# A change to a kernel

A Trainium2 kernel in Tile. Each change is traced through the code before it is run; then its result is given, and at the end why.

## The inputs

From the reference program:

~~~python
D_MODEL = 1024
BATCH = 1
SEQ = 1024
DEPTH = 1
CTX_LEN = 256
GRID_W = 64
D_CONV = 1024
CONV_W = 3
N_HEADS = 8
DK = 64
DV = 128
D_MLSTM = N_HEADS * DV
D_FF = 4 * D_MODEL
CHUNK = 128
N_DIR = 2
N_BRANCH = 2
EPS = 1e-6
STATE_SPLITS = (N_HEADS * DK, D_MLSTM, N_DIR * N_HEADS, N_DIR * N_HEADS)
REST_SPLITS = (N_HEADS * DK, D_MLSTM, D_CONV, D_CONV, D_CONV, N_BRANCH * D_MODEL)
COL_SPLITS = STATE_SPLITS + REST_SPLITS
D_IN = sum(COL_SPLITS)
N_STATE_COLS = sum(STATE_SPLITS)
COL_OFFSETS = tuple(np.cumsum(COL_SPLITS)[:-1].tolist())
STATE_OFFSETS = tuple(np.cumsum(STATE_SPLITS)[:-1].tolist())
F_GATE_OFFSET = N_HEADS * DK + D_MLSTM + N_DIR * N_HEADS
kernel_name = "hybrid_conv_mlstm_prefix_dit"
_drawn_inputs = setup_inputs
def setup_inputs(seed: int = 0) -> dict:
    key = jax.random.key(seed)
    ks = jax.random.split(key, 20)
    def nrm(k, shape, s):
        return jax.random.normal(k, shape, jnp.float32) * s
    b_in = nrm(ks[7], (DEPTH, D_IN), 0.02)
    b_in = b_in.at[:, F_GATE_OFFSET:F_GATE_OFFSET + N_DIR * N_HEADS].add(
        jnp.tile(jnp.linspace(3.0, 6.0, N_HEADS), N_DIR))
    return {
        "x": nrm(ks[0], (BATCH, SEQ, D_MODEL), 1.0),
        "c": nrm(ks[1], (BATCH, D_MODEL), 1.0),
        "ctx": nrm(ks[2], (BATCH, CTX_LEN, D_MODEL), 1.0),
        "c_ctx": nrm(ks[3], (D_MODEL,), 1.0),
        "w_mod": nrm(ks[4], (DEPTH, D_MODEL, 6 * D_MODEL), 0.5 * D_MODEL ** -0.5),
        "b_mod": nrm(ks[5], (DEPTH, 6 * D_MODEL), 0.02),
        "norm1_w": 1.0 + nrm(ks[6], (DEPTH, D_MODEL), 0.02),
        "w_in": nrm(ks[8], (DEPTH, D_MODEL, D_IN), D_MODEL ** -0.5),
        "b_in": b_in,
        "conv_w": nrm(ks[9], (DEPTH, CONV_W, D_CONV), 0.5),
        "mlstm_norm_w": 1.0 + nrm(ks[10], (DEPTH, D_MLSTM), 0.02),
        "w_conv_out": nrm(ks[11], (DEPTH, D_CONV, D_MODEL), D_CONV ** -0.5),
        "w_mlstm_out": nrm(ks[12], (DEPTH, D_MLSTM, D_MODEL), D_MLSTM ** -0.5),
        "w_out": nrm(ks[13], (DEPTH, D_MODEL, D_MODEL), D_MODEL ** -0.5),
        "norm2_w": 1.0 + nrm(ks[14], (DEPTH, D_MODEL), 0.02),
        "w_ff1": nrm(ks[15], (DEPTH, D_MODEL, D_FF), D_MODEL ** -0.5),
        "w_ff2": nrm(ks[16], (DEPTH, D_FF, D_MODEL), D_FF ** -0.5),
        "final_norm_w": 1.0 + nrm(ks[17], (D_MODEL,), 0.02),
    }
def setup_inputs(seed=0):
    import zlib
    import numpy as np
    out = dict(_drawn_inputs(seed))
    spreads = {}
    factors = {'ctx': 24.792,
     'c_ctx': 27.344,
     'norm1_w': 6.798,
     'mlstm_norm_w': 64.0,
     'norm2_w': 48.784,
     'final_norm_w': 8.045,
     'w_mlstm_out': 3.082}
    for name, (base, spread) in spreads.items():
        noise = np.random.default_rng([zlib.crc32(name.encode()), seed]).standard_normal(out[name].shape)
        drawn = base * np.exp(spread * noise) if base else spread * noise
        out[name] = __import__('jax').numpy.asarray(drawn.astype(out[name].dtype))
    for name, factor in factors.items():
        out[name] = (out[name] * factor).astype(out[name].dtype)
    return out
~~~

## The kernel

This version passes the check below. Parts that the changes do not touch are left out, as marked.

~~~python
from contextlib import ExitStack
import concourse.bass as bass
import concourse.tile as tile
from concourse import mybir
from concourse._compat import with_exitstack
F32 = mybir.dt.float32
F32R = mybir.dt.float32r
AF = mybir.ActivationFunctionType
ALU = mybir.AluOpType
PSUM = bass.MemoryType.PSUM
P = 128
D = 1024
KT = 8
T = 1024
TT = 8
NCTX = 2
H = 8
NF = 32
EPS = 1e-6
NPG = 38
NPG2 = 3
U_K, U_Q, U_O, U_X, U_GC, U_GB, U_MA, U_MB = 0, 4, 8, 16, 24, 32, 40, 48
# ... lines 23 to 29 stand in the diff
CST = {}
_off = 0
for _name, _n in (("ident", 128), ("mask", 256), ("ones", 128), ("ident2", 128), ("flip", 128), ("dsel", 128), ("t2", 64), ("e", 16), ("selh", 8), ("selht", 128), ("comb", 2)):
    if _name == "ident2":
        NCST0 = _off
    CST[_name] = (_off, _n)
    _off += _n
NCST = _off
@with_exitstack
def tile_block(ctx: ExitStack, tc: tile.TileContext, x, cx, w_mod, w_v0, w_v, w_unit, w_conv, w_mls, w_o, w_f1, w_f2, cols_d, rows_d, cst_d, out):
    nc = tc.nc
    V, A, G, PE, SY = nc.vector, nc.scalar, nc.gpsimd, nc.tensor, nc.sync
# ... lines 42 to 47 stand in the diff
        return f"{s}_{uid[0]}"
    def page(shape, dt=F32, name="pg"):
        return pg.tile(shape, dt, tag="pg", name=nm(name))
    def half(name):
        return ws.tile([P, 512], F32, tag="half", name=nm(name), bufs=4)
    cols = cpool.tile([P, NCOL], F32, name="cols")
    cst0 = cpool.tile([P, NCST0], F32, name="cst0")
    cst1 = page([P, NCST - NCST0], name="cst1")
    def col(name, i=0, n=1):
        o = COLS[name][0] + i
        return cols[:, o : o + n]
    def C(name):
        o, n = CST[name]
        if o < NCST0:
            return cst0[:, o : o + n]
        return cst1[:, o - NCST0 : o - NCST0 + n]
    ident, flip = C("ident"), C("flip")
    mask = C("mask").rearrange("p (d t) -> p d t", d=2)
    def split(src, hi, lo, eng_hi=None, eng_lo=None):
        if eng_hi is V:
            V.tensor_copy(hi, src)
        else:
            A.activation(hi, src, AF.Copy)
        (eng_lo or G).tensor_tensor(lo, src, hi.bitcast(F32), op=ALU.subtract)
# ... lines 72 to 78 stand in the diff
        return hi, lo
    pumps = []
    def pump(n=1):
        for _ in range(n):
            while pumps:
                try:
                    next(pumps[0])
                    break
                except StopIteration:
                    pumps.pop(0)
# ... lines 89 to 95 stand in the diff
    psm = ps_es.enter_context(tc.tile_pool(name="psm", bufs=1, space=PSUM))
    def bank(tag="g"):
        if tag == "g":
            return psg.tile([P, 512], F32, tag="g", name=nm("psg"))
        return psm.tile([P, 512], F32, tag=tag, name=nm("ps" + tag), bufs=2 if tag == "m" else 1)
    sig = cpool.tile([P, 16], F32, name="sig")
    A.activation(sig, col("c2", 0, 16), AF.Sigmoid)
    sil = cpool.tile([P, 8, 2], F32, name="sil")
    V.tensor_tensor(sil, col("c2", 0, 16).rearrange("p (v k) -> p k v", v=2), sig.rearrange("p (v k) -> p k v", v=2), op=ALU.mult)
    sil4 = cpool.tile([P, 8, 4], F32R, name="sil4")
    V.tensor_copy(sil4[:, :, 0:2], sil)
    V.tensor_tensor(sil4[:, :, 2:4], sil, sil4[:, :, 0:2].bitcast(F32), op=ALU.subtract)
    eps_c = cpool.tile([P, 1], F32, name="eps_c")
    V.memset(eps_c, EPS)
# ... lines 110 to 152 stand in the diff
        sd = ws.tile([P, 1], F32, tag="sd", name=nm("sd"))
        A.activation(sd, ss, AF.Sqrt, bias=eps_c, scale=1.0 / D)
# ... lines 155 to 197 stand in the diff
        for k in range(KT):
            wk = [w[0][:, k * P : (k + 1) * P], w[1][:, k * P : (k + 1) * P]]
            for i, (a, b) in enumerate(PASS):
                for hf in range(2):
                    PE.matmul(o[hf], wk[a], act[b][k][:, hf * 512 : hf * 512 + 512], start=k == 0 and i == 0, stop=k == KT - 1 and i == 2)
# ... lines 203 to 212 stand in the diff
    gzc = page([P, 2, 32], name="gzc")
    def proj_v(p):
        n = 288 if p == 0 else 256
        kper = 3 if p == 0 else 4
        wts = {}
        for i0 in range(0, KT, kper):
# ... lines 219 to 225 stand in the diff
            else:
                hi, lo = load_w(w_v[p - 1, :, i0 * 256 : (i0 + kn) * 256])
                hi = hi.rearrange("p (k n) -> p k n", n=256)
                lo = lo.rearrange("p (k n) -> p k n", n=256)
            for k in range(kn):
                wts[i0 + k] = (hi[:, k, :], lo[:, k, :])
# ... lines 232 to 238 stand in the diff
                if c < 8:
                    acts = [hT[i][k][:, c * P : (c + 1) * P] for i in range(2)]
                else:
                    cc = (k % 4) * 256 + (c - 8) * P
                    acts = [(hch, hcl)[i][k // 4][:, cc : cc + P] for i in range(2)]
                for i, (a, b) in enumerate(((0, 0), (0, 1), (1, 0))):
                    PE.matmul(o[:, :n], acts[a], wts[k][b], start=k == 0 and i == 0, stop=k == KT - 1 and i == 2)
            for hh in range(2):
                dst = va[hh][:, c, 0:128] if c < 8 else vc[hh][:, c - 8, 0:128]
                V.tensor_tensor(dst, o[:, hh * P : (hh + 1) * P], vb[:, p * 256 + hh * P : p * 256 + hh * P + P], op=ALU.add)
            if p == 0:
                dst = gz[:, c, :] if c < 8 else gzc[:, c - 8, :]
                V.tensor_tensor(dst, o[:, 256:288], gb, op=ALU.add)
# ... lines 252 to 260 stand in the diff
        o = bank()
        for k in range(KT):
            for i, (a, b) in enumerate(PASS):
                PE.matmul(o[:, :256], w[a][:, k * P : (k + 1) * P], (hch, hcl)[b][k // 4][:, cs_(k)], start=k == 0 and i == 0, stop=k == KT - 1 and i == 2)
# ... lines 265 to 273 stand in the diff
                    A.activation(
                        q2[hh][dd * 64 : dd * 64 + 64, hf * 512 : hf * 512 + 512], o[hf][hh * 64 : hh * 64 + 64, :],
                        AF.Identity, bias=col("unit_b", U_Q + p)[hh * 64 : hh * 64 + 64, :],
                    )
        return q2
    gt = {}
    for n_ in ("a", "nm", "wk", "gd"):
        gt[n_] = cpool.tile([P, 2, 8, 8], F32, name="gt_" + n_)
    wkc = cpool.tile([P, 2, 2, 8], F32, name="wkc")
    md = cpool.tile([P, 2, 8, 8], F32, name="md")
    def log_sig(f, lf, shape):
        n = shape
        t1, t2, t3 = [page([P, 512], name="ls")[: n[0], : n[1]] for _ in range(3)]
        V.tensor_scalar(t1, f, -1.0, None, op0=ALU.mult)
        V.tensor_tensor(t1, t1, f, op=ALU.min)
        A.activation(t1, t1, AF.Exp)
        V.tensor_scalar(t2, t1, 1.0, None, op0=ALU.add)
        V.tensor_scalar(t3, t2, -1.0, None, op0=ALU.add)
        V.tensor_tensor(t1, t1, t3, op=ALU.subtract)
        V.reciprocal(t3, t2)
        V.tensor_tensor(t1, t1, t3, op=ALU.mult)
        A.activation(t2, t2, AF.Ln)
        V.tensor_tensor(t1, t1, t2, op=ALU.add)
        V.scalar_tensor_tensor(lf, f, 0.0, t1, op0=ALU.min, op1=ALU.subtract)
    def gates():
        IF = cst1[:, 0:256]
        rc = {}
        for gi, n_ in ((0, "i"), (1, "f")):
            r = page([P, 2, 2, 128], name="rc" + n_)
            rc[n_] = r
            for c in range(2):
                for d in range(2):
                    o = bank("u")
                    PE.matmul(o[0:8, 0:256], gzc[:, c, gi * 16 + d * 8 : gi * 16 + d * 8 + 8], IF, start=True, stop=True)
                    V.tensor_copy(r[0:8, d, c if d == 0 else 1 - c, :], o[0:8, d * 128 : d * 128 + 128])
        ci = rc["i"].rearrange("p d c t -> p (d c t)")[0:8, :]
        cf = rc["f"].rearrange("p d c t -> p (d c t)")[0:8, :]
# ... lines 311 to 317 stand in the diff
        am = page([P, 512], name="am")[0:8, :]
        m0 = cpool.tile([P, 2], F32, name="m0")
        nmul = cpool.tile([P, 2], F32, name="nmul")
        for d in range(2):
            s_ = slice(d * 256, d * 256 + 256)
            V.tensor_tensor_scan(bsc[:, s_], lf[:, s_], zero[0:8, :], 0.0, op0=ALU.add, op1=ALU.add)
        V.tensor_tensor(ac, ci, bsc, op=ALU.subtract)
        for d in range(2):
            V.tensor_reduce(m0[0:8, d : d + 1], ac[:, d * 256 : d * 256 + 256], axis=mybir.AxisListType.X, op=ALU.max)
        V.tensor_scalar(m0[0:8, :], m0[0:8, :], 0.0, None, op0=ALU.max)
        V.tensor_scalar(nmul[0:8, :], m0[0:8, :], -1.0, None, op0=ALU.mult)
        V.tensor_tensor(m0[0:8, :], m0[0:8, :], bsc.rearrange("p (d t) -> p d t", d=2)[:, :, 255], op=ALU.add)
        for d in range(2):
            s_ = slice(d * 256, d * 256 + 256)
            A.activation(am[:, s_], ac[:, s_], AF.Exp, bias=nmul[0:8, d : d + 1])
        o = bank("u")
        for d in range(2):
            for j in range(2):
                c = j if d == 0 else 1 - j
                PE.matmul(o[:, (d * 2 + c) * 8 : (d * 2 + c) * 8 + 8], am[:, d * 256 + j * 128 : d * 256 + j * 128 + 128], ident[0:8, 0:8], start=True, stop=True)
# ... lines 338 to 340 left out
        o = bank("u")
# ... lines 342 to 358 left out
        rows = {}
        for gi, n_ in ((0, "i"), (1, "f")):
            g2 = small((2, 8, 8))
# ... lines 362 to 372 left out
        a_ = small((128,))
        V.tensor_tensor(a_, rows["i"], b_, op=ALU.subtract)
        at = small((128,))
# ... lines 376 to 396 left out
        V.tensor_reduce(mpr, sel, axis=mybir.AxisListType.X, op=ALU.add)
# ... lines 398 to 400 left out
        mu = small((128,))
        V.tensor_scalar(mu, at, mpr, None, op0=ALU.max)
        V.tensor_scalar(q4[:, 1], mu, -1.0, None, op0=ALU.mult)
        A.activation(q4[:, 2], a_, AF.Exp, bias=q4[:, 1, 127:128])
        V.tensor_tensor(b_, b_, mu, op=ALU.add)
        A.activation(q4[:, 3], b_, AF.Exp, scale=-1.0)
        dec = small((1,))
        A.activation(dec, mpr, AF.Exp, bias=q4[:, 1, 127:128])
# ... lines 409 to 411 left out
        tmp = small((4, 64))
# ... lines 413 to 430 left out
    for t_ in wqz:
        G.memset(t_, 0.0)
    def mlstm(p, va, vc, kT, kcT, q2):
# ... lines 434 to 436 left out
        for c in range(2):
            kt_ = bank("u")
            PE.transpose(kt_[:, 0:128], kcT[:, c * P : (c + 1) * P], ident)
            kw = wm.tile([P, 2, 2, 64], F32, tag="kw", name=nm("kw"))
# ... lines 441 to 444 left out
        for hh in range(2):
            for c in range(2):
                PE.matmul(uo[:, hh * 129 : hh * 129 + 129], kwc[c][:, hh].rearrange("p d k -> p (d k)"), vc[hh][:, c, :], start=c == 0, stop=c == 1)
        for hh in range(2):
# ... lines 449 to 452 left out
        for c in range(8):
            kt_ = bank("u")
            PE.transpose(kt_[:, 0:128], kT[:, c * P : (c + 1) * P], ident)
            kw = wm.tile([P, 2, 2, 64], F32, tag="kw", name=nm("kw"))
# ... lines 457 to 474 left out
        for c in range(8):
            for hh in range(2):
# ... lines 477 to 484 left out
                mv = mt[:, 128:384].rearrange("p (d t) -> p d t", d=2)
# ... lines 486 to 499 left out
                for d in range(2):
                    os_ = ot[:, d * 129 : d * 129 + 129]
                    PE.matmul(os_, sd[:, d], va[hh][:, c, :], start=True, stop=False)
                    PE.matmul(os_, wz[:, d, :], cs[hh][:, c, :], start=False, stop=True)
                o2 = ot[:, 0:258].rearrange("p (d v) -> p d v", d=2)
                dn = wm.tile([P, 2], F32, tag="dn", name=nm("dn"))
                A.activation(dn, o2[:, :, 128], AF.Abs)
                V.tensor_tensor(dn, dn, gt["gd"][:, :, c, h], op=ALU.max)
                rcp = wm.tile([P, 2], F32, tag="rcp", name=nm("rcp"))
                V.reciprocal(rcp, dn)
                n0 = wm.tile([P, 128], F32, tag="n0", name=nm("n0"))
                A.activation(n0, o2[:, 0, 0:128], AF.Copy, scale=rcp[:, 0:1])
                V.scalar_tensor_tensor(hs[hh][:, c, :], o2[:, 1, 0:128], rcp[:, 1:2], n0, op0=ALU.mult, op1=ALU.add)
                A.activation(n0, hs[hh][:, c, :], AF.Square, accum_out=ssq[hh][:, c : c + 1])
                yield
        for hh in range(2):
            h = 2 * p + hh
            A.activation(ssq[hh], ssq[hh], AF.Sqrt, bias=eps_c, scale=1.0 / 128)
            V.reciprocal(ssq[hh], ssq[hh])
            hT_ = hs[hh].rearrange("p c v -> p (c v)")
            for c0 in range(0, 8, 4):
                b = bank("u")
                for c in range(c0, c0 + 4):
                    A.activation(hs[hh][:, c, :], hs[hh][:, c, :], AF.Copy, scale=ssq[hh][:, c : c + 1])
                    PE.transpose(b[:, (c - c0) * P : (c - c0 + 1) * P], hs[hh][:, c, :], ident)
                A.activation(hT_[:, c0 * P : c0 * P + 512], b, AF.Copy, scale=col("mn", h))
                if c0:
# ... lines 527 to 537 stand in the diff
            f(o[hf], slice(hf * 512, hf * 512 + 512))
    Bh, Bl = [], []
    def o_unit(h):
        w = load_w(w_unit[U_O + h])
        o = gemm_unit(w, hT)
        while hsT[h] is None:
            pump(1)
        hi, lo = page([P, T], F32R, "Bh"), page([P, T], F32R, "Bl")
        def f(b, s):
            sg = half("sg")
            A.activation(sg, b, AF.Sigmoid, bias=col("unit_b", U_O + h))
            V.tensor_tensor(sg, sg, hsT[h][:, s], op=ALU.mult)
            split(sg, hi[:, s], lo[:, s], eng_lo=V)
        evac2(o, f)
        Bh.append(hi)
        Bl.append(lo)
    for h in range(H):
        o_unit(h)
    drain()
    B = (Bh, Bl)
    ps_es.close()
    psg = ctx.enter_context(tc.tile_pool(name="psg2", bufs=8, space=PSUM))
    pg2 = ctx.enter_context(tc.tile_pool(name="pg2", bufs=NPG2))
# ... lines 561 to 574 stand in the diff
        gated(w_mls, U_MB, B, n, lambda b, sg, s: V.tensor_tensor(t[:, s], b, sg, op=ALU.mult))
        t2.append(t)
    Ah, Al, Af = [], [], []
    def split_a():
        hi, lo = page([P, T], F32R, "Ah"), page([P, T], F32R, "Al")
        split(Af.pop(0), hi, lo)
        Ah.append(hi)
        Al.append(lo)
    for j in range(KT):
        w = load_w(w_unit[U_X + j])
        o = gemm_unit(w, hT)
# ... lines 586 to 592 stand in the diff
        av = a.rearrange("p (r t) -> p r t", t=64)
        uv = xin.rearrange("p (r t) -> p r t", t=64)
# ... lines 595 to 607 stand in the diff
            G.tensor_tensor(t2[n][:, s], t2[n][:, s], sg, op=ALU.add)
        gated(w_conv, U_MA, (Ah, Al), n, f)
    Mh, Ml = [], []
    for n in range(KT):
        hi, lo = page([P, T], F32R, "Mh"), page([P, T], F32R, "Ml")
# ... lines 613 to 679 stand in the diff
        for k in range(KT):
# ... lines 681 to 729 stand in the diff
        k, n = w.shape
        return np.ascontiguousarray(w.reshape(KT, P, n // P, P).transpose(2, 1, 0, 3).reshape(n // P, P, KT * P))
    def colv(v):
        return v.reshape(-1, P).T
    w_in, b_in = i["w_in"][0], i["b_in"][0]
    o = {}
    o["x"] = i["x"][0]
    o["cx"] = i["ctx"][0]
    o["w_mod"] = i["w_mod"][0]
    wv = w_in[:, 512:1536]
    v0 = np.concatenate([wv[:, 0:256], w_in[:, 1536:1568]], axis=1)
    o["w_v0"] = v0.reshape(KT, P, 288).transpose(1, 0, 2)
    o["w_v"] = wv[:, 256:].reshape(KT, P, 3, 256).transpose(2, 1, 0, 3).reshape(3, P, KT * 256)
    reg = [(0, 512), (1568, 512), (2080, 1024), (3104, 1024), (4128, 1024), (5152, 1024), (6176, 2048)]
    o["w_unit"] = units(np.concatenate([w_in[:, s : s + n] for s, n in reg], axis=1))
    o["w_conv"] = units(i["w_conv_out"][0])
    o["w_mls"] = units(i["w_mlstm_out"][0])
    o["w_o"] = i["w_out"][0].reshape(4, 2, P, 2, 512).transpose(3, 0, 2, 1, 4).reshape(2, 4, P, 1024)
    o["w_f1"] = units(i["w_ff1"][0])
    o["w_f2"] = i["w_ff2"][0]
    bm = i["b_mod"][0].reshape(6, D)
    parts = {
# ... lines 752 to 762 stand in the diff
    j_ = np.where(d_ == 0, c_, 7 - c_)
    s, t = r[:, None], r[None, :]
    selht = np.zeros((P, P))
    selht[:8] = (h_[None, :] == np.arange(8)[:, None])
    comb = np.zeros((P, 2))
    comb[[0, 2], 0] = 1
    comb[[1, 3], 1] = 1
    cst = {
        "ident": eye, "ident2": eye, "flip": eye[::-1], "dsel": (d_[:, None] == d_[None, :]) * 1.0,
        "t2": (r[:, None] % 64 == np.arange(64)[None, :]) * 1.0,
        "e": (d_[:, None] * 8 + j_[:, None] == np.arange(16)[None, :]) * 1.0,
        "selh": (h_[:, None] == np.arange(8)[None, :]) * 1.0,
        "mask": np.concatenate([np.where(s <= t, 0.0, -3e38), np.where(s >= t, 0.0, -3e38)], axis=1),
        "selht": selht, "comb": comb, "ones": np.ones((P, P)),
    }
    o["cst"] = np.concatenate([cst[n] for n in CST], axis=1).astype(np.float32)
    return {k: np.ascontiguousarray(v) for k, v in o.items()}
def kernel(**inputs):
# ... lines 781 to 787 left out
    for name, a in _layout({k: _np.asarray(v) for k, v in inputs.items()}).items():
        arrays[f"in_{name}_dram"] = a
        args.append(nc.dram_tensor(f"in_{name}_dram", a.shape, _mybir.dt.from_np(a.dtype), kind="ExternalInput").ap())
    args.append(nc.dram_tensor("out_0_dram", (T, D), F32, kind="ExternalOutput").ap())
# ... lines 792 to 795 left out
~~~

## The check

Each version is built for the chip and then run in the instruction-level simulator with its race detector on. The run must end, and the outputs must be finite and agree with the reference within bounds. A version can fail by a data race, a semaphore race, a deadlock, NaN or inf, wrong values, a read of memory that it has not written, or a refusal by the build. The simulator fills memory that was never written with NaN and refuses most reads of bytes that still belong to an earlier tile. Tile gives a tile its slot at its first write; tiles of one tag take their slots in the order in which the code first writes them, while other ready work may be reordered; a deadlock over slots is found when the kernel is built.

## Change 1, to the kernel above

~~~diff
--- before.py
+++ after.py
@@ -23,7 +23,7 @@
 NUNIT = 56
 COLS = {}
 _off = 0
-for _name, _n in (("unit_b", NUNIT), ("n1", 8), ("n2", 8), ("mn", 8), ("cw", 24), ("bmod", 32), ("c2", 16)):
+for _name, _n in (("unit_b", NUNIT), ("n1", 8), ("n2", 8), ("mn", 8), ("cw", 24), ("bmod", 48), ("c2", 16)):
     COLS[_name] = (_off, _n)
     _off += _n
 NCOL = _off
@@ -42,6 +42,8 @@
     cpool = ctx.enter_context(tc.tile_pool(name="cpool", bufs=1))
     pg = ctx.enter_context(tc.tile_pool(name="pg", bufs=NPG))
     ws = ctx.enter_context(tc.tile_pool(name="ws", bufs=2))
+    def dma(dst, src):
+        tc.keep_in_program_order(SY.dma_start(dst, src))
     uid = [0]
     def nm(s):
         uid[0] += 1
@@ -72,7 +74,7 @@
     def load_w(src, eng_lo=None, eng_hi=None):
         n = 1024
         st = ws.tile([P, n], F32, tag="wst", name=nm("wst"))
-        SY.dma_start(st, src)
+        dma(st, src)
         hi = ws.tile([P, n], F32R, tag="whi", name=nm("whi"))
         lo = ws.tile([P, n], F32R, tag="wlo", name=nm("wlo"))
         split(st, hi, lo, eng_hi, eng_lo)
@@ -89,7 +91,7 @@
     def drain():
         while pumps:
             pump()
-    SY.dma_start(cols, cols_d)
+    dma(cols, cols_d)
     ps_es = ExitStack()
     wm = ps_es.enter_context(tc.tile_pool(name="wm", bufs=2))
     psg = ps_es.enter_context(tc.tile_pool(name="psg", bufs=4, space=PSUM))
@@ -110,43 +112,24 @@
     xs = {}
     def load_x(t, src):
         xt = page([P, D], name="x")
-        SY.dma_start(xt, src)
+        dma(xt, src)
         return xt
+    def wide(st, eng_hi=None, eng_lo=None):
+        hi, lo = page([P, 1024], F32R, "whi"), page([P, 1024], F32R, "wlo")
+        split(st, hi, lo, eng_hi, eng_lo)
+        return hi, lo
+    def load_wide(src, **kw):
+        st = page([P, 1024], name="wst")
+        dma(st, src)
+        return wide(st, **kw)
+    def load_wide_s(src, **kw):
+        st = ws.tile([P, 1024], F32, tag="wst", name=nm("wst"))
+        dma(st, src)
+        return wide(st, **kw)
     for t in range(4):
         xs[t] = load_x(t, x[t * P : (t + 1) * P, :])
-    SY.dma_start(cst0, cst_d[:, :NCST0])
-    SY.dma_start(cst1, cst_d[:, NCST0:])
-    mrow = [bank() for _ in range(4)]
-    for k in range(KT):
-        for s in range(2):
-            hi, lo = load_w(w_mod[k * P : (k + 1) * P, s * D : (s + 1) * D], eng_lo=V)
-            for hf in range(2):
-                o = mrow[2 * s + hf][0:4, :]
-                PE.matmul(o, sil4[:, k, :], hi[:, hf * 512 : hf * 512 + 512], start=k == 0, stop=False)
-                PE.matmul(o, sil4[:, k, :], lo[:, hf * 512 : hf * 512 + 512], start=False, stop=k == KT - 1)
-    mrow_sb = page([P, 1024], name="mrow")
-    mrow_sb2 = page([P, 1024], name="mrow2")
-    for i in range(4):
-        dst = (mrow_sb, mrow_sb2)[i // 2][0:4, (i % 2) * 512 : (i % 2) * 512 + 512]
-        if i % 2:
-            A.copy(dst, mrow[i][0:4, :])
-        else:
-            V.tensor_copy(dst, mrow[i][0:4, :])
-    mcol = bank("u")
-    for i in range(16):
-        PE.matmul(mcol[:, 2 * i : 2 * i + 2], (mrow_sb, mrow_sb2)[i // 8][0:4, (i % 8) * P : (i % 8 + 1) * P], C("comb")[0:4, :], start=True, stop=True)
-    mc = mcol[:, 0:32].rearrange("p (i v) -> p v i", v=2)
-    shv = cpool.tile([P, 2, 8], F32, name="shv")
-    scv = cpool.tile([P, 2, 8], F32, name="scv")
-    for v in range(2):
-        V.tensor_tensor(shv[:, v, :], mc[:, v, 0:8], col("bmod", 0, 8), op=ALU.add)
-        V.tensor_tensor(scv[:, v, :], mc[:, v, 8:16], col("bmod", 8, 8), op=ALU.add)
-        V.scalar_tensor_tensor(scv[:, v, :], scv[:, v, :], 1.0, col("n1", 0, 8), op0=ALU.add, op1=ALU.mult)
-    for t in range(4, 8):
-        xs[t] = load_x(t, x[t * P : (t + 1) * P, :])
-    for t in range(NCTX):
-        xs[8 + t] = load_x(8 + t, cx[t * P : (t + 1) * P, :])
-    def rstd_of(xt, tag):
+    dma(cst0, cst_d[:, :NCST0])
+    def rstd_of(xt):
         ss = ws.tile([P, 1], F32, tag="ss", name=nm("ss"))
         junk = page([P, D], name="junk")
         A.activation(junk, xt, AF.Square, accum_out=ss)
@@ -155,43 +138,63 @@
         rs = ws.tile([P, 1], F32, tag="rs", name=nm("rs"))
         V.reciprocal(rs, sd)
         return rs
-    def norm_rows(groups, nt, h32, gname):
-        for gi, tiles in groups:
-            hats = []
-            for t in tiles:
-                rs = rstd_of(xs[t], gname)
-                V.tensor_scalar(xs[t], xs[t], rs, None, op0=ALU.mult)
-                hats.append(xs[t])
-            for k in range(KT):
-                b = bank()
-                for j, xh in enumerate(hats):
-                    PE.transpose(b[:, j * P : (j + 1) * P], xh[:, k * P : (k + 1) * P], ident)
-                n = len(hats) * P
-                yield gi, k, b[:, :n]
-    hh_, hl_ = [], []
+    xT = [page([P, T], name="xT") for _ in range(KT)]
+    cT = [page([P, 4, 256], name="cT") for _ in range(2)]
+    def rows_to_features(tiles, dst):
+        for t in tiles:
+            rs = rstd_of(xs[t])
+            V.tensor_scalar(xs[t], xs[t], rs, None, op0=ALU.mult)
+        for k in range(KT):
+            b = bank()
+            for j, t in enumerate(tiles):
+                PE.transpose(b[:, j * P : (j + 1) * P], xs[t][:, k * P : (k + 1) * P], ident)
+            A.copy(dst(k), b[:, : len(tiles) * P])
+    mcol = bank("u")
+    mc = mcol[:, 0:64].rearrange("p (i v) -> p i v", v=4)
+    V.memset(mcol[:, 0:64], 0.0)
+    n = 0
     for k in range(KT):
-        hh_.append(page([P, T], F32R, "hh"))
-        hl_.append(page([P, T], F32R, "hl"))
-    def modulate_split(b, hi, lo, s, sh, n, i):
-        tmp = half("mtmp")
-        if i % 2:
-            A.activation(tmp[:, :n], b, AF.Identity, scale=s, bias=sh)
-        else:
-            V.tensor_scalar(tmp[:, :n], b, s, sh, op0=ALU.mult, op1=ALU.add)
-        if i % 2:
-            V.tensor_copy(hi, tmp[:, :n])
-        else:
-            A.activation(hi, tmp[:, :n], AF.Copy)
-        (G if i % 2 else V).tensor_tensor(lo, tmp[:, :n], hi.bitcast(F32), op=ALU.subtract)
-    for gi, k, b in norm_rows([(0, range(0, 4)), (1, range(4, 8))], 512, None, "x"):
-        sl = slice(gi * 512, gi * 512 + 512)
-        modulate_split(b, hh_[k][:, sl], hl_[k][:, sl], scv[:, 0, k : k + 1], shv[:, 0, k : k + 1], 512, k)
+        for s in range(2):
+            hi, lo = load_wide(w_mod[k * P : (k + 1) * P, s * D : (s + 1) * D], eng_lo=G if n % 3 == 2 else V)
+            for i in range(KT):
+                for w_ in (hi, lo):
+                    PE.matmul(mc[:, s * 8 + i, :], w_[:, i * P : (i + 1) * P], sil4[:, k, :], start=n == 0 and i == 0 and w_ is hi, stop=k == KT - 1 and w_ is lo)
+            n += 1
+        if k == 2:
+            rows_to_features(range(0, 4), lambda k: xT[k][:, 0:512])
+    wk0 = load_wide(w_unit[U_K], eng_lo=V)
+    wq0 = load_wide(w_unit[U_Q])
+    for t in range(4, 8):
+        xs[t] = load_x(t, x[t * P : (t + 1) * P, :])
+    for t in range(NCTX):
+        xs[8 + t] = load_x(8 + t, cx[t * P : (t + 1) * P, :])
+    dma(cst1, cst_d[:, NCST0:])
+    mcs = half("mcs")[:, 0:64].rearrange("p (i v) -> p i v", v=4)
+    V.tensor_copy(mcs, mc)
+    mod1 = cpool.tile([P, 2, 2, 8], F32, name="mod1")
+    mv = mcs.rearrange("p (s k) v -> p v s k", s=2)
+    V.tensor_tensor(mod1, mv[:, 0:2], mv[:, 2:4], op=ALU.add)
+    for v in range(2):
+        V.tensor_tensor(mod1[:, v].rearrange("p s k -> p (s k)"), mod1[:, v].rearrange("p s k -> p (s k)"), col("bmod", 0, 16), op=ALU.add)
+        V.scalar_tensor_tensor(mod1[:, v, 1], mod1[:, v, 1], 1.0, col("n1", 0, 8), op0=ALU.add, op1=ALU.mult)
+    hh_ = [page([P, T], F32R, "hh") for _ in range(KT)]
+    hl_ = [page([P, T], F32R, "hl") for _ in range(KT)]
+    def modulate_split(src, hi, lo, sh, sc, i, keep=None):
+        n = src.free_size()
+        tmp = keep if keep is not None else half("mtmp")[:, :n]
+        V.tensor_scalar(tmp, src, sc, sh, op0=ALU.mult, op1=ALU.add)
+        if hi is not None:
+            A.activation(hi, tmp, AF.Copy)
+            (G if i % 2 else V).tensor_tensor(lo, tmp, hi.bitcast(F32), op=ALU.subtract)
+    def mod_half(g):
+        sl = slice(g * 512, g * 512 + 512)
+        for k in range(KT):
+            modulate_split(xT[k][:, sl], hh_[k][:, sl], hl_[k][:, sl], mod1[:, 0, 0, k : k + 1], mod1[:, 0, 1, k : k + 1], k)
+    mod_half(0)
     hch = [page([P, 1024], F32R, "hch") for _ in range(2)]
     hcl = [page([P, 1024], F32R, "hcl") for _ in range(2)]
     def cs_(k):
         return slice((k % 4) * 256, (k % 4) * 256 + 256)
-    for gi, k, b in norm_rows([(0, range(8, 10))], 256, None, "c"):
-        modulate_split(b, hch[k // 4][:, cs_(k)], hcl[k // 4][:, cs_(k)], scv[:, 1, k : k + 1], shv[:, 1, k : k + 1], 256, k)
     PASS = ((0, 0), (0, 1), (1, 0))
     def gemm_unit(w, act, banks=None, pumpn=1):
         o = [bank(), bank()]
@@ -203,10 +206,23 @@
             pump(pumpn)
         return o
     hT = (hh_, hl_)
+    def gemm_half(w, act, hf, o):
+        for k in range(KT):
+            for i, (a, b) in enumerate(PASS):
+                for w_, o_ in zip(w, o):
+                    PE.matmul(o_, w_[a][:, k * P : (k + 1) * P], act[b][k][:, hf * 512 : hf * 512 + 512], start=k == 0 and i == 0, stop=k == KT - 1 and i == 2)
+    kq0 = [[bank(), bank()], [bank(), bank()]]
+    gemm_half((wk0, wq0), hT, 0, kq0[0])
+    rows_to_features(range(4, 8), lambda k: xT[k][:, 512:1024])
+    mod_half(1)
+    gemm_half((wk0, wq0), hT, 1, kq0[1])
+    rows_to_features(range(8, 10), lambda k: cT[k // 4][:, k % 4, :])
+    for k in range(KT):
+        modulate_split(cT[k // 4][:, k % 4, :], hch[k // 4][:, cs_(k)], hcl[k // 4][:, cs_(k)], mod1[:, 1, 0, k : k + 1], mod1[:, 1, 1, k : k + 1], k)
     vb = page([P, 1024], name="vb")
-    SY.dma_start(vb, rows_d[0:1, 0:1024].to_broadcast([P, 1024]))
+    dma(vb, rows_d[0:1, 0:1024].to_broadcast([P, 1024]))
     gb = wm.tile([P, 32], F32, name="gb", bufs=1)
-    SY.dma_start(gb, rows_d[0:1, 1024:1056].to_broadcast([P, 32]))
+    dma(gb, rows_d[0:1, 1024:1056].to_broadcast([P, 32]))
     kb8 = cpool.tile([P, 4], F32, name="kb8")
     V.tensor_scalar(kb8, col("unit_b", U_K, 4), 0.125, None, op0=ALU.mult)
     gz = page([P, 8, 32], name="gz")
@@ -219,7 +235,7 @@
             kn = min(kper, KT - i0)
             if p == 0:
                 st = page([P, kper, n], F32, "v0s")
-                SY.dma_start(st[:, :kn, :], w_v0[:, i0 : i0 + kn, :])
+                dma(st[:, :kn, :], w_v0[:, i0 : i0 + kn, :])
                 hi = page([P, kper, n], F32R, "v0h")
                 lo = page([P, kper, n], F32R, "v0l")
                 split(st[:, :kn, :], hi[:, :kn, :], lo[:, :kn, :], eng_lo=V)
@@ -232,7 +248,7 @@
         va = [page([P, 8, 129], name="va") for _ in range(2)]
         vc = [wm.tile([P, 2, 129], F32, tag="vc", name=nm("vc"), bufs=4) for _ in range(2)]
         for t_ in va + vc:
-            G.memset(t_[:, :, 128:129], 1.0)
+            tc.keep_in_program_order(G.memset(t_[:, :, 128:129], 1.0))
         for c in range(8 + 2):
             o = bank()
             for k in range(KT):
@@ -252,9 +268,9 @@
             pump(1)
         return va, vc
     def proj_k(p):
-        w = load_w(w_unit[U_K + p])
+        w = load_w(w_unit[U_K + p]) if p else wk0
         kT = page([P, T], name="kT")
-        o = gemm_unit(w, hT)
+        o = gemm_unit(w, hT) if p else [kq0[0][0], kq0[1][0]]
         for hf in range(2):
             A.activation(kT[:, hf * 512 : hf * 512 + 512], o[hf], AF.Identity, bias=kb8[:, p : p + 1], scale=0.125)
         kcT = wm.tile([P, 256], F32, tag="kcT", name=nm("kcT"))
@@ -265,9 +281,8 @@
         A.activation(kcT, o[:, :256], AF.Identity, bias=kb8[:, p : p + 1], scale=0.125)
         return kT, kcT
     def proj_q(p):
-        w = load_w(w_unit[U_Q + p])
         q2 = [page([P, T], name="q2") for _ in range(2)]
-        o = gemm_unit(w, hT)
+        o = gemm_unit(load_w(w_unit[U_Q + p]), hT) if p else [kq0[0][1], kq0[1][1]]
         for hf in range(2):
             for hh in range(2):
                 for dd in range(2):
@@ -311,7 +326,7 @@
         lf = page([P, 512], name="lfc")[0:8, :]
         log_sig(cf, lf, (8, 512))
         zero = page([P, 256], name="zero")
-        G.memset(zero, 0.0)
+        tc.keep_in_program_order(G.memset(zero, 0.0))
         pk = page([P, 2, 512], name="pk")
         bsc = pk[0:8, 0, :]
         ac = pk[0:8, 1, :]
@@ -527,11 +542,15 @@
                     hsT[h] = hT_
                 yield
     for p in range(4):
-        va, vc = proj_v(p)
-        if p == 0:
+        if p:
+            va, vc = proj_v(p)
+            kT, kcT = proj_k(p)
+            q2 = proj_q(p)
+        else:
+            kT, kcT = proj_k(p)
+            q2 = proj_q(p)
+            va, vc = proj_v(p)
             pumps.append(gates())
-        kT, kcT = proj_k(p)
-        q2 = proj_q(p)
         pumps.append(mlstm(p, va, vc, kT, kcT, q2))
     def evac2(o, f):
         for hf in range(2):
@@ -561,14 +580,40 @@
     def page2(shape, dt=F32, name="pg2"):
         return pg2.tile(shape, dt, tag="pg2", name=nm(name))
     def gated(w_proj, mu, act, n, f):
-        w = load_w(w_proj[n])
-        oy = gemm_unit(w, act)
-        w = load_w(w_unit[mu + n])
-        om = gemm_unit(w, hT)
+        om = gemm_unit(load_w(w_unit[mu + n]), hT, pumpn=0)
+        sg = [half("sg") for _ in range(2)]
         for hf in range(2):
-            sg = half("sg")
-            A.activation(sg, om[hf], AF.Sigmoid, bias=col("unit_b", mu + n))
-            f(oy[hf], sg, slice(hf * 512, hf * 512 + 512))
+            A.activation(sg[hf], om[hf], AF.Sigmoid, bias=col("unit_b", mu + n))
+        oy = gemm_unit(load_w(w_proj[n]), act, pumpn=0)
+        for hf in range(2):
+            f(oy[hf], sg[hf], slice(hf * 512, hf * 512 + 512))
+        pump(2)
+    m2 = cpool.tile([P, 4, 8], F32, name="m2")
+    def mod_rest():
+        for s in range(4):
+            acc = page([P, D], name="macc")
+            for k in range(KT):
+                st = pg2.tile([P, D], F32, tag="mst", name=nm("mst"), bufs=1)
+                dma(st, w_mod[k * P : (k + 1) * P, (s + 2) * D : (s + 3) * D])
+                if k == 0:
+                    V.tensor_scalar(acc, st, sil[:, k, 0:1], None, op0=ALU.mult)
+                else:
+                    V.scalar_tensor_tensor(acc, st, sil[:, k, 0:1], acc, op0=ALU.mult, op1=ALU.add)
+                yield
+            b = bank()
+            for k in range(KT):
+                PE.matmul(b[:, 2 * k : 2 * k + 2], acc[:, k * P : (k + 1) * P], C("ones")[:, 0:2], start=True, stop=True)
+            V.tensor_tensor(m2[:, s], b[:, 0:16].rearrange("p (k v) -> p k v", v=2)[:, :, 0], col("bmod", 16 + 8 * s, 8), op=ALU.add)
+        V.scalar_tensor_tensor(m2[:, 2], m2[:, 2], 1.0, col("n2", 0, 8), op0=ALU.add, op1=ALU.mult)
+    def grow(s):
+        g = page([P, D], name="grow")
+        for hf in range(2):
+            b = bank()
+            for k in range(4):
+                PE.transpose(b[:, k * P : (k + 1) * P], m2[:, s, 4 * hf + k : 4 * hf + k + 1].to_broadcast([P, P]), ident)
+            A.copy(g[:, hf * 512 : hf * 512 + 512], b)
+        return g
+    pumps.append(mod_rest())
     t2 = []
     for n in range(KT):
         t = page2([P, T], name="t2") if n < NPG2 else page([P, T], name="t2")
@@ -586,7 +631,8 @@
         xin = page([P, T], name="xin")
         evac2(o, lambda b, s: A.activation(xin[:, s], b, AF.Identity, bias=col("unit_b", U_X + j)))
         w = load_w(w_unit[U_GC + j])
-        o = gemm_unit(w, hT)
+        o = gemm_unit(w, hT, pumpn=0)
+        pump(3)
         evac2(o, lambda b, s: V.scalar_tensor_tensor(xin[:, s], b, col("unit_b", U_GC + j), xin[:, s], op0=ALU.add, op1=ALU.mult))
         a = page([P, T], name="cva")
         V.tensor_scalar(a, xin, col("cw", 8 + j), None, op0=ALU.mult)
@@ -595,13 +641,14 @@
         V.scalar_tensor_tensor(av[:, :, 1:64], uv[:, :, 0:63], col("cw", j), av[:, :, 1:64], op0=ALU.mult, op1=ALU.add)
         V.scalar_tensor_tensor(av[:, :, 0:63], uv[:, :, 1:64], col("cw", 16 + j), av[:, :, 0:63], op0=ALU.mult, op1=ALU.add)
         w = load_w(w_unit[U_GB + j])
-        o = gemm_unit(w, hT)
+        o = gemm_unit(w, hT, pumpn=0)
         evac2(o, lambda b, s: V.scalar_tensor_tensor(a[:, s], b, col("unit_b", U_GB + j), a[:, s], op0=ALU.add, op1=ALU.mult))
         Af.append(a)
         if j < 4:
             split_a()
     while Af:
         split_a()
+    drain()
     for n in range(KT):
         def f(b, sg, s):
             V.tensor_tensor(sg, b, sg, op=ALU.mult)
@@ -613,67 +660,35 @@
         split(t2[n], hi, lo, eng_lo=V if n % 2 else G)
         Mh.append(hi)
         Ml.append(lo)
-    def mod_section(s):
-        acc = page([P, D], name="macc")
-        for k in range(KT):
-            st = ws.tile([P, D], F32, tag="wst", name=nm("mst"))
-            SY.dma_start(st, w_mod[k * P : (k + 1) * P, s * D : (s + 1) * D])
-            if k == 0:
-                V.tensor_scalar(acc, st, sil[:, k, 0:1], None, op0=ALU.mult)
-            else:
-                V.scalar_tensor_tensor(acc, st, sil[:, k, 0:1], acc, op0=ALU.mult, op1=ALU.add)
-        return acc
-    def mod_row(s, ri):
-        acc = mod_section(s)
-        g = page([P, D], name="grow")
-        SY.dma_start(g, rows_d[0:1, ri : ri + D].to_broadcast([P, D]))
+    g1 = grow(0)
+    x1 = [None] * TT
+    h2f = [page([P, 2, 512], name="h2f") for _ in range(4)]
+    h2h = [page([P, T], F32R, "h2h") for _ in range(KT)]
+    h2l = [page([P, T], F32R, "h2l") for _ in range(KT)]
+    h2 = (h2h, h2l)
+    for tg in range(2):
+        for t in range(4 * tg, 4 * tg + 4):
+            x1[t] = page2([P, D], name="x1") if t < NPG2 else page([P, D], name="x1")
+            dma(x1[t], x[t * P : (t + 1) * P, :])
         for hf in range(2):
             s_ = slice(hf * 512, hf * 512 + 512)
-            b = bank()
-            PE.matmul(b, C("ones"), acc[:, s_], start=True, stop=True)
-            V.tensor_tensor(g[:, s_], b, g[:, s_], op=ALU.add)
-        return g
-    def mod_cols(s, ci, dst):
-        acc = mod_section(s)
-        b = bank()
-        for k in range(KT):
-            PE.matmul(b[:, 2 * k : 2 * k + 2], acc[:, k * P : (k + 1) * P], C("ones")[:, 0:2], start=True, stop=True)
-        V.tensor_tensor(dst, b[:, 0:16].rearrange("p (k v) -> p k v", v=2)[:, :, 0], col("bmod", ci, 8), op=ALU.add)
-    g1 = mod_row(2, 1056)
-    sh2 = cpool.tile([P, 8], F32, name="sh2")
-    sc2 = cpool.tile([P, 8], F32, name="sc2")
-    mod_cols(3, 16, sh2)
-    mod_cols(4, 24, sc2)
-    V.scalar_tensor_tensor(sc2, sc2, 1.0, col("n2", 0, 8), op0=ALU.add, op1=ALU.mult)
-    x1 = []
-    for t in range(TT):
-        xt = page2([P, D], name="x1") if t < NPG2 else page([P, D], name="x1")
-        SY.dma_start(xt, x[t * P : (t + 1) * P, :])
-        x1.append(xt)
-    for hf in range(2):
-        s_ = slice(hf * 512, hf * 512 + 512)
-        wt = []
-        for q in range(4):
-            st = ws.tile([P, 1024], F32, tag="wst", name=nm("wst"))
-            SY.dma_start(st, w_o[hf, q])
-            hi, lo = page([P, 1024], F32R, "woh"), page([P, 1024], F32R, "wol")
-            split(st, hi, lo)
-            wt.append((hi, lo))
-        for t in range(TT):
-            b = bank()
-            for k in range(KT):
-                ks = slice((k % 2) * 512, (k % 2) * 512 + 512)
-                for i, (a_, w_) in enumerate(PASS):
-                    PE.matmul(b, (Mh, Ml)[a_][k][:, t * P : (t + 1) * P], wt[k // 2][w_][:, ks], start=k == 0 and i == 0, stop=k == KT - 1 and i == 2)
-            tmp = half("otmp")
-            V.tensor_tensor(tmp, b, g1[:, s_], op=ALU.mult)
-            G.tensor_tensor(x1[t][:, s_], x1[t][:, s_], tmp, op=ALU.add)
-    h2h = [page([P, T], F32R, "h2h") for _ in range(KT)]
-    h2l = [page([P, T], F32R, "h2l") for _ in range(KT)]
-    for g in range(2):
+            bs = [bank() for _ in range(4)]
+            for q in range(4):
+                w = load_w(w_o[hf, q])
+                for kk in range(2):
+                    k = 2 * q + kk
+                    for j, b in enumerate(bs):
+                        t = 4 * tg + j
+                        for i, (a_, w_) in enumerate(PASS):
+                            PE.matmul(b, (Mh, Ml)[a_][k][:, t * P : (t + 1) * P], w[w_][:, kk * 512 : kk * 512 + 512], start=k == 0 and i == 0, stop=k == KT - 1 and i == 2)
+            for j, b in enumerate(bs):
+                t = 4 * tg + j
+                tmp = half("otmp")
+                V.tensor_tensor(tmp, b, g1[:, s_], op=ALU.mult)
+                (G if j % 2 else V).tensor_tensor(x1[t][:, s_], x1[t][:, s_], tmp, op=ALU.add)
         hats = []
-        for t in range(4 * g, 4 * g + 4):
-            rs = rstd_of(x1[t], "n2")
+        for t in range(4 * tg, 4 * tg + 4):
+            rs = rstd_of(x1[t])
             xh = page([P, D], name="xh")
             V.tensor_scalar(xh, x1[t], rs, None, op0=ALU.mult)
             hats.append(xh)
@@ -681,49 +696,68 @@
             b = bank()
             for j, xh in enumerate(hats):
                 PE.transpose(b[:, j * P : (j + 1) * P], xh[:, k * P : (k + 1) * P], ident)
-            s_ = slice(g * 512, g * 512 + 512)
-            modulate_split(b, h2h[k][:, s_], h2l[k][:, s_], sc2[:, k : k + 1], sh2[:, k : k + 1], 512, k)
-    h2 = (h2h, h2l)
-    g2 = mod_row(5, 1056 + 1024)
+            sl = slice(tg * 512, tg * 512 + 512)
+            if tg == 0:
+                modulate_split(b, None, None, m2[:, 1, k : k + 1], m2[:, 2, k : k + 1], k, keep=h2f[k // 2][:, k % 2, :])
+            else:
+                modulate_split(b, h2h[k][:, sl], h2l[k][:, sl], m2[:, 1, k : k + 1], m2[:, 2, k : k + 1], k)
+        if tg == 0:
+            w1_0 = [load_wide(w_f1[f]) for f in range(4)]
+    for k in range(KT):
+        split(h2f[k // 2][:, k % 2, :], h2h[k][:, 0:512], h2l[k][:, 0:512], eng_lo=G if k % 2 else V)
+    g2 = grow(3)
     NB = 4
+    fw = None
     for blk in range(NF // NB):
-        fh, fl, w2 = [], [], []
-        for f in range(NB):
-            w = load_w(w_f1[blk * NB + f])
-            o = gemm_unit(w, h2)
-            hi, lo = page([P, T], F32R, "fh"), page([P, T], F32R, "fl")
-            def f2(b, s):
-                r = half("relu")
-                A.activation(r, b, AF.Relu)
-                A.activation(r, r, AF.Square)
-                split(r, hi[:, s], lo[:, s], eng_hi=V)
-            evac2(o, f2)
-            fh.append(hi)
-            fl.append(lo)
-        for f in range(NB):
-            st = ws.tile([P, 1024], F32, tag="wst", name=nm("wst"))
-            fi = blk * NB + f
-            SY.dma_start(st, w_f2[fi * P : (fi + 1) * P, :])
-            hi, lo = page([P, 1024], F32R, "w2h"), page([P, 1024], F32R, "w2l")
-            split(st, hi, lo)
-            w2.append((hi, lo))
-        for t in range(TT):
-            o = [bank(), bank()]
+        fh = [page([P, T], F32R, "fh") for _ in range(NB)]
+        fl = [page([P, T], F32R, "fl") for _ in range(NB)]
+        w2 = []
+        def relu2(f, b, hf):
+            s = slice(hf * 512, hf * 512 + 512)
+            r = half("relu")
+            A.activation(r, b, AF.Relu)
+            A.activation(r, r, AF.Square)
+            split(r, fh[f][:, s], fl[f][:, s], eng_hi=V, eng_lo=V)
+        def load_w2(f):
+            w2.append(load_wide_s(w_f2[(blk * NB + f) * P : (blk * NB + f + 1) * P, :]))
+        if blk == 0:
+            for hf in range(2):
+                o = [bank() for _ in range(NB)]
+                gemm_half(w1_0, h2, hf, o)
+                for f in range(NB):
+                    relu2(f, o[f], hf)
             for f in range(NB):
-                for i, (a_, w_) in enumerate(PASS):
-                    for hf in range(2):
-                        PE.matmul(o[hf], (fh, fl)[a_][f][:, t * P : (t + 1) * P], w2[f][w_][:, hf * 512 : hf * 512 + 512], start=f == 0 and i == 0, stop=f == NB - 1 and i == 2)
-            def f3(b, s):
-                tmp = half("ftmp")
-                V.tensor_tensor(tmp, b, g2[:, s], op=ALU.mult)
-                G.tensor_tensor(x1[t][:, s], x1[t][:, s], tmp, op=ALU.add)
-            evac2(o, f3)
-    fw = page([P, D], name="fw")
-    SY.dma_start(fw, rows_d[0:1, 1056 + 2048 : 1056 + 3072].to_broadcast([P, D]))
-    for t in range(TT):
-        rs = rstd_of(x1[t], "n3")
-        V.scalar_tensor_tensor(x1[t], x1[t], rs, fw, op0=ALU.mult, op1=ALU.mult)
-        SY.dma_start(out[t * P : (t + 1) * P, :], x1[t])
+                load_w2(f)
+        else:
+            for f in range(NB):
+                o = gemm_unit(load_w(w_f1[blk * NB + f]), h2)
+                for hf in range(2):
+                    relu2(f, o[hf], hf)
+                load_w2(f)
+        for tp in range(TT // 2):
+            o = [[bank(), bank()] for _ in range(2)]
+            for fs in (range(NB - 1), range(NB - 1, NB)):
+                for j in range(2):
+                    t = 2 * tp + j
+                    for f in fs:
+                        for i, (a_, w_) in enumerate(PASS):
+                            for hf in range(2):
+                                PE.matmul(o[j][hf], (fh, fl)[a_][f][:, t * P : (t + 1) * P], w2[f][w_][:, hf * 512 : hf * 512 + 512], start=f == 0 and i == 0, stop=f == NB - 1 and i == 2)
+            last = blk == NF // NB - 1
+            for j in range(2):
+                t = 2 * tp + j
+                for hf in range(2):
+                    s = slice(hf * 512, hf * 512 + 512)
+                    tmp = half("ftmp")
+                    V.tensor_tensor(tmp, o[j][hf], g2[:, s], op=ALU.mult)
+                    (V if last else G).tensor_tensor(x1[t][:, s], x1[t][:, s], tmp, op=ALU.add)
+                if last:
+                    if fw is None:
+                        fw = page([P, D], name="fw")
+                        dma(fw, rows_d[0:1, 1056:2080].to_broadcast([P, D]))
+                    rs = rstd_of(x1[t])
+                    V.scalar_tensor_tensor(x1[t], x1[t], rs, fw, op0=ALU.mult, op1=ALU.mult)
+                    dma(out[t * P : (t + 1) * P, :], x1[t])
 def _layout(i):
     import numpy as np
     def units(w):
@@ -752,11 +786,11 @@
         "unit_b": colv(np.concatenate([b_in[s : s + n] for s, n in reg])),
         "n1": colv(i["norm1_w"][0]), "n2": colv(i["norm2_w"][0]), "mn": colv(i["mlstm_norm_w"][0]),
         "cw": colv(i["conv_w"][0].reshape(-1)),
-        "bmod": colv(bm[[0, 1, 3, 4]].reshape(-1)),
+        "bmod": colv(bm.reshape(-1)),
         "c2": np.concatenate([colv(i["c"][0]), colv(i["c_ctx"])], axis=1),
     }
     o["cols"] = np.concatenate([parts[n] for n in COLS], axis=1)
-    o["rows"] = np.concatenate([b_in[512:1568], bm[2], bm[5], i["final_norm_w"]])[None, :]
+    o["rows"] = np.concatenate([b_in[512:1568], i["final_norm_w"]])[None, :]
     r = np.arange(P)
     eye = np.eye(P)
     d_, c_, h_ = r // 64, (r // 8) % 8, r % 8
~~~

### Trace

1. Hunks in diff order.
- `bmod` grows from 32 to 48 columns.
- `dma` wraps `SY.dma_start` in `tc.keep_in_program_order`.
- `load_wide` and `load_wide_s` put hi/lo (and, in the first, the staging tile) in `pg` pages.
- Modulation: one PSUM tile `mcol` (tag `u`), 64 columns; `xT` and `cT` pages; `mod1`.
- `cst1` is loaded later.
- `gemm_half` and `kq0`: four `g` banks filled before `proj_k(0)` and `proj_q(0)`.
- For p = 0, K and Q come before V, and `gates` is queued after them.
- `gated` computes its gate first; `mod_rest` is pumped, with tag `mst` in `pg2`.
- Output projection runs by token group; `h2f`, `w1_0`, and the FF blocks are rearranged.
- `_layout`: `bmod` holds all six rows; `rows` loses `bm[2]` and `bm[5]`.

2. Does `mcol` accumulate correctly? `start=n == 0 and i == 0 and w_ is hi` is true for one matmul only. The Trainium skill's PSUM page says that such a matmul clears the bits of the whole bank over the quadrants written, and that a later matmul without the flag overwrites where the bit is clear and adds where it is set. So at n = 0, i = 1 the four columns are overwritten by hi and then added to by lo. At n = 1 columns 32 to 63 are first overwritten. At n = 15 all 64 columns add. The memset precedes all of them, and M = 128 covers every quadrant. By these bits the accumulation is sound.

3. Are the modulation indices right? `sil4` holds (hi v0, hi v1, lo v0, lo v1), and `mv[:, 0:2] + mv[:, 2:4]` adds hi to lo with shape [128, 2, 2, 8]. Bias columns 0 to 15 are rows 0 and 1. `16 + 8 * s` gives rows 2, 3, 4, 5, matching `(s + 2) * D`. The final norm row now starts at 512+512+32 = 1056, as `rows_d[0:1, 1056:2080]` reads. The values agree.

4. Pages in the prefix, out of 38. At `rows_to_features(range(4, 8), ...)`: xT 8, xs 6, wk0/wq0 hi and lo 4, cst1 1, hh and hl 16, junk 1, making 36. This fits.

5. PSUM banks of tag `g`: `psg` comes from `ps_es` with `bufs=4`, and `bank()` without a tag takes `g`. `mcol` is `bank("u")`, from another pool, so it takes none of the four. First use at k = 2: `rows_to_features(range(0, 4), ...)` cycles eight tiles, each released by its `A.copy`. At that point no `kq0` tile has been written.

6. Next, `gemm_half((wk0, wq0), hT, 0, kq0[0])` first-writes two `g` tiles. Their readers are only in `proj_k(0)`, `o = ... [kq0[0][0], kq0[1][0]]`, and in `proj_q(0)`, `[kq0[0][1], kq0[1][1]]`. Held: 2. `rows_to_features(range(4, 8), ...)` then cycles eight tiles through the remaining 2 slots, each freed by its copy into an `xT` page that already has its slot. That passes.

7. `gemm_half((wk0, wq0), hT, 1, kq0[1])` first-writes two more. Held: 4 of 4. The next code line is `rows_to_features(range(8, 10), lambda k: cT[k // 4][:, k % 4, :])`. Its first trip, k = 0, executes `b = bank()` and transposes into it: a fifth `g` tile, with none of the four released.

8. Can reordering rescue it, by running the reads of `kq0` early? The first reader is `A.activation(kT[:, hf * 512 : hf * 512 + 512], o[hf], ...)`. For p = 0 its inputs are `o` and `kb8`, which do not depend on `cT`, so by data alone it could move ahead. But `kT = page([P, T], name="kT")` has tag `pg`, and this activation is its first write. In code order, the first writes on tag `pg` before it are `cT[0]` and `cT[1]` (the `A.copy` in the very call that is stuck), then `hch`, `hcl` and `vb`. Tiles of one tag are first written in code order, so `kT` cannot take a slot before `cT[0]`. The readers in `proj_q` write `q2`, two more `pg` pages, later still.

9. The cycle, with its edges:
- `A.copy` into `cT[0]` waits for the transposes into the fifth `g` tile.
- That tile waits for the release of one of the four `kq0` tiles.
- The release waits for an activation into `kT` or `q2`.
- That write waits, on tag `pg`, for the first write of `cT[0]`.

Is there spare room elsewhere? Free `pg` pages do not help, because the order of first writes is the constraint. Tag `u` does not help, because `bank()` asks for `g`. Does an earlier tile count fewer? `gemm_half` writes both entries of `o` for each `hf`, through `zip(w, o)`, so four distinct tiles are live. Nothing printed between the second `gemm_half` and the call reads any of them.

10. Remaining places, briefly. In the t2 loop: hh/hl 16, B 16, t2 5, macc 1, making 38. At the last `split_a`: 16 + 5 + 14 + 1 + 2 = 38, with `macc` already gone, since 16 pumps and then 11 per j exceed the 32 yields by j = 1. FF block 0: x1 5, w1_0 8, h2 16, g2 1, fh and fl 8, making 38; with w2 in place of w1_0 it is also 38. All these fit exactly. Tag `mst` adds 4096 bytes; the SBUF total cannot be formed because some tile allocations are left out. The later start of `gates` raises page pressure in p = 1 to 3, but its yields and small tiles stand in left-out lines, so that stays open.

11. Weighing: arithmetic and indices hold up. The bank count in steps 7 to 9 fails on every schedule, because neither side of the cycle can be moved under the first-write order. It would be met while slots are assigned, before any value is computed. The forecast is a deadlock over slots, found by the build.

Verdict before the run: it deadlocks (chance of passing: 6 in 100).

### Result

The version deadlocked.

~~~text
DeadlockException: Deadlock detected!
Tile psg_174_852 (needed by I-853, InstMatmult from kernel.py::150) is waiting for a slot of tag 'g' of pool 'psg' (bufs=4); all of that tag's slots are held by psg_130_624, psg_131_625, psg_132_626, psg_133_627.
If the tiles on a line above must be live at the same time, raise bufs= for their tag or give some of them another tag.
  line 826, in kernel: with _tile.TileContext(nc) as tc:
~~~

## Why change 1 failed

Another version passed the same check. Against the failing version:

~~~diff
--- before.py
+++ after.py
@@ -145,7 +145,7 @@
             rs = rstd_of(xs[t])
             V.tensor_scalar(xs[t], xs[t], rs, None, op0=ALU.mult)
         for k in range(KT):
-            b = bank()
+            b = bank("m")
             for j, t in enumerate(tiles):
                 PE.transpose(b[:, j * P : (j + 1) * P], xs[t][:, k * P : (k + 1) * P], ident)
             A.copy(dst(k), b[:, : len(tiles) * P])
@@ -158,7 +158,7 @@
             hi, lo = load_wide(w_mod[k * P : (k + 1) * P, s * D : (s + 1) * D], eng_lo=G if n % 3 == 2 else V)
             for i in range(KT):
                 for w_ in (hi, lo):
-                    PE.matmul(mc[:, s * 8 + i, :], w_[:, i * P : (i + 1) * P], sil4[:, k, :], start=n == 0 and i == 0 and w_ is hi, stop=k == KT - 1 and w_ is lo)
+                    PE.matmul(mc[:, s * 8 + i, :], w_[:, i * P : (i + 1) * P], sil4[:, k, :], start=n == 0 and i == 0 and w_ is hi, stop=n == 2 * KT - 1 and i == KT - 1 and w_ is lo)
             n += 1
         if k == 2:
             rows_to_features(range(0, 4), lambda k: xT[k][:, 0:512])
@@ -594,7 +594,7 @@
             acc = page([P, D], name="macc")
             for k in range(KT):
                 st = pg2.tile([P, D], F32, tag="mst", name=nm("mst"), bufs=1)
-                dma(st, w_mod[k * P : (k + 1) * P, (s + 2) * D : (s + 3) * D])
+                A.dma_start(st, w_mod[k * P : (k + 1) * P, (s + 2) * D : (s + 3) * D])
                 if k == 0:
                     V.tensor_scalar(acc, st, sil[:, k, 0:1], None, op0=ALU.mult)
                 else:
@@ -674,7 +674,7 @@
             s_ = slice(hf * 512, hf * 512 + 512)
             bs = [bank() for _ in range(4)]
             for q in range(4):
-                w = load_w(w_o[hf, q])
+                w = load_w(w_o[hf, q], eng_lo=V)
                 for kk in range(2):
                     k = 2 * q + kk
                     for j, b in enumerate(bs):
~~~

The four tiles of `kq0 = [[bank(), bank()], [bank(), bank()]]` need all four slots of tag `g` (`bufs=4`), each from its first write. `gemm_half(..., 0, kq0[0])` writes two tiles and `gemm_half(..., 1, kq0[1])` two more. Their only readers are the activations in `proj_k(0)` and `proj_q(0)`. Before those, `rows_to_features(range(8, 10), ...)` runs `b = bank()`, a fifth `g` tile.

The name counter confirms the place. `kq0` is 130 to 133; the call for tiles 4 to 7 takes 134 to 157 (16 names for the statistics, 8 banks), `mod_half(1)` 158 to 165, the statistics of tiles 8 and 9 166 to 173. So `psg_174_852` is the transpose bank of k = 0.

The readers cannot move ahead. They first-write `kT` and `q2` on tag `pg`, behind `cT[0]`, whose first write is the `A.copy` out of that fifth bank. The deciding rule, first writes of one tag in code order, is the check's; the message gives the four holders.

In the repair `b = bank("m")` puts these transposes on a tag of pool `psm` with two buffers, each freed by its own `A.copy`. That cures the cycle. The `stop=`, `A.dma_start` and `eng_lo=V` edits do not touch it.

On a chip. The build stops while the instructions are being ordered, so no program exists and nothing reaches a chip.

The trace in hindsight. Steps 7 to 9 decided it: four `kq0` tiles live, a fifth requested, and the readers held behind `cT[0]` on tag `pg`. The message names the same four holders and the waiting matmul instruction.

Step 2 is false in "At n = 15 all 64 columns add": n = 15 has s = 1, so only columns 32 to 63 are added to; columns 0 to 31 get their last addition at n = 14. The conclusion on accumulation does not depend on it.

The pump count in step 10 holds: 16 + 11 + 11 = 38 by j = 1, against 32 yields. The page pressure from the later `gates` rested on left-out lines; the passing version keeps that order and built. No second fault was named.

To carry over. When PSUM tiles are filled early and read later, count the live tiles of their tag at each `bank()` call in between. Then check whether the readers' own output tiles must be first-written after those calls.
